# A change to a kernel

A Trainium2 kernel in Tile. Each change is traced through the code before it is run; then its result is given, and at the end why.

## The inputs

From the reference program:

~~~python
D_MODEL = 1024
BATCH = 1
SEQ = 256
DEPTH = 1
D_MIX = D_MODEL
ATTN_HEADS = 8
ATTN_HD = 64
ATTN_W = ATTN_HEADS * ATTN_HD
MOBA_BLOCK = 256
MOBA_TOPK = 3
Q_BLOCK = 128
REC_HEADS = 4
REC_DK = 128
REC_DV = 128
REC_W = REC_HEADS * REC_DK
REC_VW = REC_HEADS * REC_DV
REC_CHUNK = 64
PEER_HEADS = 8
PEER_NKEYS = 128
PEER_N = PEER_NKEYS * PEER_NKEYS
PEER_DKEY = 256
PEER_TOPK = 16
PEER_TOKEN_BLOCK = 128
NORM_EPS = 1e-6
IN_WIDTHS = [ATTN_W, ATTN_W, ATTN_W, REC_W, REC_W, REC_VW, REC_VW]
IN_COLS = sum(IN_WIDTHS)
IN_SPLITS = [int(c) for c in np.cumsum(IN_WIDTHS)[:-1]]
kernel_name = 'hymba_moba_hgrn2_peer_block'
_drawn_inputs = setup_inputs
def setup_inputs(seed: int = 0) -> dict:
    key = jax.random.key(seed)
    ks = jax.random.split(key, 12)
    nrm = jax.random.normal
    x = nrm(ks[0], (BATCH, SEQ, D_MODEL), jnp.float32)
    norm1_g = 1.0 + 0.05 * nrm(ks[1], (DEPTH, D_MODEL), jnp.float32)
    w_in = nrm(ks[2], (DEPTH, D_MODEL, IN_COLS), jnp.float32) * D_MODEL ** -0.5
    rec_lb_logits = 0.5 * nrm(ks[3], (DEPTH + 1, REC_W), jnp.float32)
    rec_norm_g = 1.0 + 0.05 * nrm(ks[4], (DEPTH, REC_VW), jnp.float32)
    w_out = nrm(ks[5], (DEPTH, D_MIX, D_MODEL), jnp.float32) * D_MIX ** -0.5
    norm2_g = 1.0 + 0.05 * nrm(ks[6], (DEPTH, D_MODEL), jnp.float32)
    peer_wq = nrm(ks[7], (DEPTH, D_MODEL, PEER_HEADS * PEER_DKEY), jnp.float32) * D_MODEL ** -0.5
    peer_subkeys = nrm(ks[8], (DEPTH, PEER_HEADS, 2, PEER_NKEYS, PEER_DKEY // 2), jnp.float32) * (PEER_DKEY // 2) ** -0.5
    peer_u = nrm(ks[9], (DEPTH, PEER_N, D_MODEL), jnp.float32) * D_MODEL ** -0.5
    peer_v = 0.1 * nrm(ks[10], (DEPTH, PEER_N, D_MODEL), jnp.float32)
    normf_g = 1.0 + 0.05 * nrm(ks[11], (D_MODEL,), jnp.float32)
    return {'x': x, 'norm1_g': norm1_g, 'w_in': w_in, 'rec_lb_logits': rec_lb_logits,
            'rec_norm_g': rec_norm_g, 'w_out': w_out, 'norm2_g': norm2_g, 'peer_wq': peer_wq,
            'peer_subkeys': peer_subkeys, 'peer_u': peer_u, 'peer_v': peer_v, 'normf_g': normf_g}
def setup_inputs(seed=0):
    import zlib
    import numpy as np
    out = dict(_drawn_inputs(seed))
    spreads = {}
    factors = {'rec_lb_logits': 2.678, 'rec_norm_g': 2.937, 'norm2_g': 4.997}
    for name, (base, spread) in spreads.items():
        noise = np.random.default_rng([zlib.crc32(name.encode()), seed]).standard_normal(out[name].shape)
        drawn = base * np.exp(spread * noise) if base else spread * noise
        out[name] = __import__('jax').numpy.asarray(drawn.astype(out[name].dtype))
    for name, factor in factors.items():
        out[name] = (out[name] * factor).astype(out[name].dtype)
    return out
~~~

## The kernel

This version passes the check below. Parts that the changes do not touch are left out, as marked.

~~~python
from contextlib import ExitStack
import numpy as np
import concourse.bass as bass
import concourse.tile as tile
from concourse import mybir
from concourse._compat import with_exitstack
F32 = mybir.dt.float32
F32R = mybir.dt.float32r
F16 = mybir.dt.float16
I32 = mybir.dt.int32
U32 = mybir.dt.uint32
AF = mybir.ActivationFunctionType
OP = mybir.AluOpType
AX = mybir.AxisListType
PSUM = bass.MemoryType.PSUM
T = 256
D = 1024
EPS = 1e-6
# ... lines 19 to 32 stand in the diff
    psH = ctx.enter_context(tc.tile_pool(name="psH", bufs=2, space=PSUM))
    psG = ctx.enter_context(tc.tile_pool(name="psG", bufs=2, space=PSUM))
    pre_cm = tc.tile_pool(name="pre", bufs=1)
    pre = pre_cm.__enter__()
    ctx.enter_context(tc.manual_schedule())
    def dump(name, ap):
        if name in dbg:
            nc.sync.dma_start(dbg[name], ap)
    def bank(pool, name):
        return pool.tile([128, 512], F32, name=name, tag=pool.name)
    units = ([w_in[i] for i in range(14)] + [w_out[i] for i in range(4)] + [wq[i] for i in range(8)]
             + [pu[i] for i in range(64)] + [pv[i] for i in range(64)])
# ... lines 45 to 75 stand in the diff
    nc.gpsimd.dma_start(recgt, bass.AP(tensor=recg.tensor, offset=recg.offset, ap=[[0, 128], [1, 512]]))
    ones = pre.tile([128, 128], F32)
    nc.gpsimd.memset(ones, 1.0)
    epst = perm.tile([128, 1], F32)
    nc.gpsimd.memset(epst, EPS)
    kp = pre.tile([128, 128], I32)
    nc.gpsimd.iota(kp, pattern=[[1, 128]], base=0, channel_multiplier=-1)
    negd = pre.tile([128, 384], F32)
    nc.gpsimd.iota(negd[:, 0:128], pattern=[[1, 128]], base=0, channel_multiplier=-1,
# ... lines 85 to 92 stand in the diff
    rowt = pre.tile([128, 32], I32)
    nc.gpsimd.iota(rowt, pattern=[[0, 32]], base=0, channel_multiplier=1)
    rmask = pre.tile([128, 16, 64], F32, tag="D", bufs=2)
    nc.gpsimd.memset(rmask, 1.0)
# ... lines 97 to 110 stand in the diff
        nc.scalar.activation(xTt, xTt, AF.Square)
# ... lines 112 to 126 stand in the diff
        lv = lo.rearrange("p (c n) -> p c n", c=8)
        for dc in range(8):
            nc.tensor.matmul(p, hv[:, dc], xh[:, dc], start=(dc == 0), stop=False)
            nc.tensor.matmul(p, hv[:, dc], xl[:, dc], start=False, stop=False)
        for dc in range(8):
            nc.tensor.matmul(p, lv[:, dc], xh[:, dc], start=False, stop=(dc == 7))
    def mm_row(s, j, acc, xh, xl):
        h, lo = HL.pop(s)
        hv = h.rearrange("p (c n) -> p c n", c=2)
        lv = lo.rearrange("p (c n) -> p c n", c=2)
        for w, terms in ((hv, (xh, xl)), (lv, (xh,))):
            for c in range(2):
                dc = 2 * j + c
                for tt in range(2):
                    for xx in terms:
# ... lines 142 to 170 stand in the diff
        nc.vector.tensor_scalar(m, negd, 0.0, NEG, op0=OP.is_gt, op1=OP.mult)
        nc.vector.tensor_add(negd, negd, m)
        nc.vector.tensor_single_scalar(rowt, rowt, 31, op=OP.bitwise_and)
        xo = pre.tile([128, 32], I32, name="xo")
        nc.vector.tensor_tensor(xo, rowt, colt, op=OP.bitwise_xor)
        gt = pre.tile([128, 32], I32, name="gt")
        nc.vector.tensor_tensor(gt, colt, rowt, op=OP.is_gt)
        nc.vector.tensor_tensor(eye, colt, rowt, op=OP.is_equal)
# ... lines 179 to 194 stand in the diff
    cum = pre.tile(B4, F32)
# ... lines 196 to 214 stand in the diff
        nc.scalar.activation(sg, qq[:, h], AF.Sigmoid)
        PS["sg", h] = sg
    def ev_q2(h):
        nc.vector.tensor_mul(qq[:, h], qq[:, h], PS.pop(("sg", h)))
    def scan():
        nc.vector.tensor_scalar(lf, lf, 0.0, None, op0=OP.min)
        f2 = "p a b -> p (a b)"
        nc.vector.tensor_tensor_scan(cum.rearrange(f2), rmask.rearrange(f2), lf.rearrange(f2), 0.0,
                                     op0=OP.mult, op1=OP.add)
        dump("cum", cum)
# ... lines 225 to 231 stand in the diff
        if m == 1:
            nc.vector.tensor_copy(tv[:, :, 0:1], kv[:, :, 0:1])
            nc.vector.tensor_mul(tv[:, :, 1:2], qv[:, :, 1:2], lv_view(ft, 1)[:, :, 1:2])
            return
# ... lines 236 to 244 stand in the diff
        p = bank(psG, "pl")
        PS["lv", m] = p
        pw = p[:, 0:256].rearrange("p (i h t) -> p i h t", i=2, h=4)
        for i in range(2):
            for j in range(4):
                c = slice(i * 128 + j * 32, i * 128 + j * 32 + 32)
                for h in range(4):
                    nc.tensor.matmul(pw[j * 32:j * 32 + 32, i, h], a[:, h, c], b[:, h, c], start=True, stop=True,
                                     tile_position=(0, j * 32))
    accv = acc.rearrange("p i h t -> p (i h) t")
    def small_sel(m):
        p = PS.pop(("lv", m))[:, 0:256].rearrange("p (g t) -> p g t", t=32)
        if m == 0:
            nc.vector.tensor_mul(accv, p, eye[:, None, :].to_broadcast([128, 8, 32]))
# ... lines 259 to 275 stand in the diff
        nc.vector.tensor_mul(tq, pr, qq)
        TT["k"], TT["q"], TT["e"] = tk, tq, e
    PD = {}
    def mid_mm():
        for i in range(2):
            PD[i] = bank(psA, "pD")
        t = TT[32]
# ... lines 283 to 293 left out
    def cross_scale():
# ... lines 295 to 297 left out
    def cross_mm():
# ... lines 299 to 303 left out
    def assemble():
        for i in range(2):
            pv_ = PD[i].rearrange("p (h t) -> p h t", h=4)
            for b in range(2):
                s0 = 64 * b
                nc.scalar.copy(ST[s0:s0 + 32, i, :, s0 + 32:s0 + 64], pv_[s0:s0 + 32, :, s0 + 32:s0 + 64])
            nc.scalar.copy(ST[0:64, i, :, 64:128], pv_[0:64, :, 64:128])
# ... lines 311 to 327 stand in the diff
            PS["o", tt] = p
            for h in range(4):
                c = slice(h * 128, h * 128 + 128)
                if tt == 0:
                    nc.tensor.matmul(p[:, c], ST[:, 0, h], vr[:, 0, c], start=True, stop=True)
                else:
                    nc.tensor.matmul(p[:, c], ST[:, 2, h], vr[:, 0, c], start=True, stop=False)
# ... lines 335 to 369 stand in the diff
    SB = perm.tile([128, 8, 384], F32, tag="hn")
    mx = pre.tile([128, 2, 8], F32)
    sm = pre.tile([128, 2, 8], F32)
    def ev_qa(j, ps):
        nc.vector.scalar_tensor_tensor(qa[:, j], ps[:, 0:T], 0.125, rbc, op0=OP.mult, op1=OP.mult)
    def ev_ka(j, ps):
        nc.vector.tensor_mul(ka[:, j], ps[:, 0:T], rbc)
    def att_s(tt, h0, n):
# ... lines 378 to 385 left out
    def att_bias(tt, h0, n):
# ... lines 387 to 393 left out
    def att_max(tt):
# ... lines 395 to 397 left out
    def att_exp(tt, h):
        c = slice(0, 128) if tt == 0 else slice(128, 384)
        nc.scalar.activation(SB[:, h, c], SB[:, h, c], AF.Exp, bias=mx[:, tt, h:h + 1],
                             accum_out=sm[:, tt, h:h + 1])
    PTs = []
    def att_tr(g):
        p = bank(psG, "pt2")
        pw = p.rearrange("p (c t) -> p c t", c=4)
# ... lines 406 to 413 left out
        if g % 2 == 0:
            PTs.append(pre.tile([128, 2, 4, 128], F32, name="PT", tag="tq", bufs=3))
# ... lines 416 to 418 left out
    def att_pv():
        for tt in range(2):
            p = bank(psG, "pv")
            PS["pv", tt] = p
            for h in range(8):
                c = slice(h * 64, h * 64 + 64)
                if tt == 0:
                    nc.tensor.matmul(p[:, c], pt_of(h), va[:, 0, c], start=True, stop=True)
                else:
# ... lines 428 to 485 stand in the diff
    st = {"last": 0, "acc": 0.0, "T": 0}
    def run_bg(s, budget):
        st["acc"] = min(st["acc"] + budget, 2 * budget)
        while bg and st["acc"] > 0 and s >= st["last"] + bg[0][1]:
            cost, _, f, a = bg.pop(0)
            f(*a)
            st["acc"] -= cost
            st["last"] = s
    def open_big():
        pre_cm.__exit__(None, None, None)
        bigp = ctx.enter_context(tc.tile_pool(name="bigp", bufs=1))
        big = bigp.tile([128, 128 - NA, T], F32, name="bigB")
        flat = big.rearrange("p c t -> p (c t)")
        PS["mid"] = tc.tile_pool(name="mid", bufs=1)
        mid = PS["mid"].__enter__()
        def cut(a, n, dt=F32):
            v = flat[:, (a - NA) * T:(a - NA + n) * T]
            return v if dt == F32 else v.bitcast(dt)
        PS["bigB"] = big
        PS["hg"] = cut(16, 8).rearrange("p (c t) -> p c t", c=8)
        PS["hgH"] = mid.tile([128, 8, T], F32R, name="hgH")
        PS["hgL"] = mid.tile([128, 8, T], F32R, name="hgL")
        PS["EQ"] = cut(64, 16, F16).rearrange("p (r n) -> p r n", r=2)
        PS["JC"] = cut(80, 4, F16).rearrange("p (g k j) -> p g k j", g=8, k=16)
        PS["jk"] = cut(48, 4)
        PS["rbc"] = cut(52, 1)
        PS["sk"] = cut(40, 8).rearrange("p (c n) -> p c n", c=16)
        PS["qp"] = cut(24, 16).rearrange("p (c t) -> p c t", c=16)
        PS["V"] = cut(84, 2).rearrange("p (i h c k) -> p i h c k", i=2, h=8, c=2)
        PS["IX"] = cut(86, 2, U32).rearrange("p (i h c k) -> p i h c k", i=2, h=8, c=2)
        PS["IXF"] = cut(88, 1, F16).rearrange("p (i h c k) -> p i h c k", i=2, h=8, c=2)
        PS["C"] = cut(90, 4).rearrange("p (i h k) -> p i h k", i=2, h=8)
        PS["SV"] = cut(94, 1).rearrange("p (i h k) -> p i h k", i=2, h=8)
        PS["PX"] = cut(95, 1, U32).rearrange("p (i h k) -> p i h k", i=2, h=8)
        PS["dec"] = cut(96, 8, F16).rearrange("p (r n) -> p r n", r=16)
        PS["I12"] = cut(104, 2).rearrange("p (r n) -> p r n", r=2)
        PS["S2"] = cut(106, 2).rearrange("p (r n) -> p r n", r=4)
        PS["SC"] = cut(112, 16).rearrange("p (i h c n) -> p i h c n", i=2, h=8, c=2)
    def open_a():
        PS["mid"].__exit__(None, None, None)
        ap = ctx.enter_context(tc.tile_pool(name="bigpa", bufs=1))
        PS["bigA"] = ap.tile([128, NA, T], F32, name="bigA")
    def chunk(c):
        return PS["bigA"][:, c] if c < NA else PS["bigB"][:, c - NA]
    def chunks(a, b):
        if a < min(b, NA):
            yield a, min(b, NA), PS["bigA"][:, a:min(b, NA)]
        if max(a, NA) < b:
# ... lines 534 to 553 stand in the diff
                       allow_small_or_imprecise_dtypes=True)
    HN = {}
    def norm2_b():
        for tt in range(2):
            nc.scalar.activation(PS["jk"], hT[:, tt], AF.Square, accum_out=ss2[:, tt:tt + 1])
        nc.scalar.activation(ss2, ss2, AF.Sqrt, bias=epst, scale=1.0 / D)
# ... lines 560 to 562 left out
        for tt in range(2):
# ... lines 564 to 567 left out
    def norm2_d(a):
        hg = PS["hg"]
        nc.vector.tensor_mul(hg[:, a:a + 4], hg[:, a:a + 4], PS["rbc"][:, None, :].to_broadcast([128, 4, T]))
# ... lines 571 to 574 left out
    def ev_qp(j, p):
# ... lines 576 to 582 left out
    def scores(h):
        p = bank(psG, "psc")
        pw = p.rearrange("p (i c n) -> p i c n", i=2, c=2)
        for tt in range(2):
# ... lines 587 to 598 left out
    RT = {}
    def routing():
# ... lines 601 to 651 left out
        def gates():
            sv = SV.rearrange("p i h k -> p (i h) k")
            nc.vector.tensor_sub(ge, sv, sv[:, :, 0:1].to_broadcast([128, 16, 16]))
            nc.scalar.activation(ge, ge, AF.Exp)
        def gates2():
            nc.vector.tensor_reduce(gs, ge, axis=AX.X, op=OP.add)
            nc.vector.reciprocal(gs, gs)
# ... lines 659 to 672 stand in the diff
                for r in range(2):
# ... lines 674 to 684 stand in the diff
                bg.append((0.7, 0, topk, (SV[:, tt, h], PX[:, tt, h], C[:, tt, h], PS["S2"][:, h % 4, 0:64])))
        bg.append((4.5, 0, decode, ()))
        bg.append((0.4, 0, gates, ()))
        for which in range(2):
            for tt in range(2):
                bg.append((2.2, 0, look1, (which, tt)))
                bg.append((2.2, 0, look2, (which, tt)))
                bg.append((1.5, 0, look3, (which, tt)))
# ... lines 693 to 716 stand in the diff
            C = st["C"]
            for a, b, v in chunks(0, C):
                nc.vector.tensor_mul(v[:, :, t0:t0 + 4], pw[:, a:b], v[:, :, t0:t0 + 4])
# ... lines 720 to 725 stand in the diff
        if t < T:
            nc.scalar.activation(big[:, t:T], p[:, t:T], AF.Gelu)
        if t > 0:
            tmp = wp.tile([128, T], F32, name="tmp", tag="wh")
            nc.scalar.activation(tmp[:, 0:t], p[:, 0:t], AF.Gelu)
            nc.vector.tensor_mul(big[:, 0:t], tmp[:, 0:t], big[:, 0:t])
        st["C"] = c + 1
    WS = {}
    def wsplit(c):
# ... lines 735 to 738 left out
        nc.scalar.copy(wh, chunk(c))
        nc.vector.tensor_sub(wl, chunk(c), wh.bitcast(F32))
        WS[c] = (wh, wl)
    def tail():
        pool = perm.tile([128, 3, D], F32, name="fin", tag="hn")
# ... lines 744 to 777 stand in the diff
            n = ORD[g]
            if n in ("f", "q", "qa", "ka"):
                p = bank(psH, "pp")
                mm_col(s, p[:, 0:T], XH, XL)
# ... lines 782 to 788 stand in the diff
                mm_row(s, j, PS[n], XH, XL)
        elif s < S_WQ:
# ... lines 791 to 818 stand in the diff
            wsplit(0)
            tail()
# ... lines 821 to 826 stand in the diff
            run_bg(s, 1.1)
# ... lines 828 to 836 stand in the diff
    X = np.asarray(x)[0]
    W = np.asarray(w_in)[0]
    qa, ka, va, qr, fr, ir, gr = [W[:, i * 512:(i + 1) * 512] for i in range(7)]
    def col(w):
        n = w.shape[1] // 256
# ... lines 842 to 849 stand in the diff
        "xT": c(X.T.reshape(8, 128, 256).transpose(1, 0, 2)),
        "x": c(X.reshape(2, 128, 1024).transpose(1, 0, 2)),
        "lbl": c(np.asarray(rec_lb_logits).reshape(2, 4, 128).transpose(2, 0, 1)),
        "recg": c(np.asarray(rec_norm_g).reshape(512)),
        "g1": c(np.asarray(norm1_g).reshape(8, 128).T),
        "g2": c(np.asarray(norm2_g).reshape(8, 128).T),
# ... lines 856 to 860 left out
def kernel(**inputs):
# ... lines 862 to 865 left out
    for name, a in layouts(**inputs).items():
        arrays["in_" + name] = a
        args.append(nc.dram_tensor("in_" + name, a.shape, mybir.dt.from_np(a.dtype), kind="ExternalInput").ap())
    args.append(nc.dram_tensor("out_0", (128, 2, D), F32, kind="ExternalOutput").ap())
# ... lines 870 to 874 left out
~~~

## The check

Each version is built for the chip and then run in the instruction-level simulator with its race detector on. The run must end, and the outputs must be finite and agree with the reference within bounds. A version can fail by a data race, a semaphore race, a deadlock, NaN or inf, wrong values, a read of memory that it has not written, or a refusal by the build. The simulator fills memory that was never written with NaN and refuses most reads of bytes that still belong to an earlier tile. Tile gives a tile its slot at its first write; tiles of one tag take their slots in the order in which the code first writes them, while other ready work may be reordered; a deadlock over slots is found when the kernel is built. The race detector takes semaphore waits and drains, with what follows from them, as order. Queue order serves between TensorE's matmuls and transposes, except in the row-tile case below; on another engine it does not order a compute instruction's write after an earlier compute instruction's read, whatever the distance. It also counts as data races, when nothing orders them, two engines on one PSUM bank and 32-partition quadrant, reads included; two matmuls from different row tiles of one tiling mode into one bank and quadrant; and two Pool instructions in which different Q7 cores both read or both write the same 16 partitions, the cores being counted from each operand's start partition. A wait on an engine's compute instruction covers its earlier compute instructions. Most reads of SBUF or PSUM bytes last written under another tensor's name are refused, padding included.

## Change 1, to the kernel above

~~~diff
--- before.py
+++ after.py
@@ -19,14 +19,15 @@
 NEG = -1e30
 GS = 1024.0
 NA = 16
+TAILN = 3
 @with_exitstack
 def block_kernel(ctx: ExitStack, tc: tile.TileContext, xT, x, lbl, recg, g1, g2, gf, skT,
                  w_in, w_out, wq, pu, pv, out, dbg=None, last_step=None):
     nc = tc.nc
     dbg = dbg or {}
     perm = ctx.enter_context(tc.tile_pool(name="perm", bufs=1))
-    rawp = ctx.enter_context(tc.tile_pool(name="rawp", bufs=3))
-    splp = ctx.enter_context(tc.tile_pool(name="splp", bufs=3))
+    rawp = ctx.enter_context(tc.tile_pool(name="rawp", bufs=4))
+    splp = ctx.enter_context(tc.tile_pool(name="splp", bufs=4))
     wp = ctx.enter_context(tc.tile_pool(name="wp", bufs=2))
     dram = ctx.enter_context(tc.tile_pool(name="dram", bufs=1, space=bass.MemoryType.DRAM))
     psA = ctx.enter_context(tc.tile_pool(name="psA", bufs=4, space=PSUM))
@@ -45,31 +46,31 @@
     S_OUT, S_WQ, S_U, S_V = 28, 36, 52, 180
     NS = 2 * len(units)
     raws, HL = {}, {}
-    def load(i):
-        if i < len(units):
-            r = rawp.tile([128, 2048], F32, name="raw")
-            raws[i] = r
-            nc.sync.dma_start(r, units[i])
+    def load(s):
+        if s < NS:
+            r = rawp.tile([128, 1024], F32, name="raw")
+            raws[s] = r
+            nc.sync.dma_start(r, units[s // 2][:, (s % 2) * 1024:(s % 2 + 1) * 1024])
     def split(s):
         if s >= NS:
             return
-        r = raws[s // 2][:, (s % 2) * 1024:(s % 2 + 1) * 1024]
+        r = raws.pop(s)
         h = splp.tile([128, 1024], F32R, name="sh")
         lo = splp.tile([128, 1024], F32R, name="sl")
         nc.scalar.copy(h, r)
         nc.vector.tensor_sub(lo, r, h.bitcast(F32))
         HL[s] = (h, lo)
-        if s % 2 == 1:
-            load(s // 2 + 3)
+        load(s + 4)
+    lbt = perm.tile([128, 2, 4], F32)
+    nc.scalar.dma_start(lbt, lbl)
+    g1t = perm.tile([128, 8], F32)
+    nc.scalar.dma_start(g1t, g1)
     xTt = pre.tile([128, 8, T], F32, tag="xt")
-    nc.sync.dma_start(xTt[:, 0:4], xT[:, 0:4])
-    nc.sync.dma_start(xTt[:, 4:8], xT[:, 4:8])
-    g1t = perm.tile([128, 8], F32)
-    nc.gpsimd.dma_start(g1t, g1)
-    for i in range(3):
+    nc.sync.dma_start(xTt[:, 0:2], xT[:, 0:2])
+    nc.sync.dma_start(xTt[:, 2:5], xT[:, 2:5])
+    nc.sync.dma_start(xTt[:, 5:8], xT[:, 5:8])
+    for i in range(4):
         load(i)
-    lbt = perm.tile([128, 2, 4], F32)
-    nc.gpsimd.dma_start(lbt, lbl)
     g2t = perm.tile([128, 8], F32)
     nc.gpsimd.dma_start(g2t, g2)
     recgt = pre.tile([128, 512], F32)
@@ -85,8 +86,8 @@
                    allow_small_or_imprecise_dtypes=True)
     nc.gpsimd.iota(negd[:, 128:384], pattern=[[1, 256]], base=-128, channel_multiplier=-1,
                    allow_small_or_imprecise_dtypes=True)
-    iota16 = perm.tile([128, 128], F16)
-    nc.gpsimd.iota(iota16, pattern=[[1, 128]], base=0, channel_multiplier=0,
+    iotaR = perm.tile([128, 128, 4], F16)
+    nc.gpsimd.iota(iotaR, pattern=[[1, 128], [0, 4]], base=0, channel_multiplier=0,
                    allow_small_or_imprecise_dtypes=True)
     colt = pre.tile([128, 32], I32)
     nc.gpsimd.iota(colt, pattern=[[1, 32]], base=0, channel_multiplier=0)
@@ -97,14 +98,26 @@
     nc.gpsimd.memset(rmask[:, :, 0:1], 0.0)
     ST = pre.tile([128, 3, 4, 128], F32)
     nc.gpsimd.memset(ST, 0.0)
-    xg = pre.tile([128, 8, T], F32, tag="b0")
+    lb = perm.tile([128, 4], F32)
+    oml = perm.tile([128, 4], F32)
+    lbm = perm.tile([128, 4], F32)
+    lbe = perm.tile([128, 2, 4], F32)
+    nc.vector.tensor_max(lbm, lbt[:, 0], lbt[:, 1])
+    nc.vector.tensor_sub(lbe, lbt, lbm[:, None, :].to_broadcast([128, 2, 4]))
+    nc.scalar.activation(lbe, lbe, AF.Exp)
     XH = pre.tile([128, 8, T], F32R)
     XL = pre.tile([128, 8, T], F32R)
-    for a in range(0, 8, 4):
-        for dc in range(a, a + 4):
-            nc.vector.tensor_scalar(xg[:, dc], xTt[:, dc], g1t[:, dc:dc + 1], None, op0=OP.mult)
-        nc.scalar.copy(XH[:, a:a + 4], xg[:, a:a + 4])
-        nc.vector.tensor_sub(XL[:, a:a + 4], xg[:, a:a + 4], XH[:, a:a + 4].bitcast(F32))
+    for dc in range(8):
+        g = g1t[:, dc:dc + 1]
+        nc.scalar.activation(XH[:, dc], xTt[:, dc], AF.Copy, scale=g)
+        nc.vector.scalar_tensor_tensor(XL[:, dc], xTt[:, dc], g, XH[:, dc].bitcast(F32), op0=OP.mult, op1=OP.subtract)
+        if dc == 1:
+            split(0)
+    def lower_bound():
+        nc.vector.tensor_add(lbm, lbe[:, 0], lbe[:, 1])
+        nc.vector.reciprocal(lbm, lbm)
+        nc.vector.tensor_mul(lb, lbe[:, 0], lbm)
+        nc.vector.tensor_scalar(oml, lb, -1.0, 1.0, op0=OP.mult, op1=OP.add)
     rbc = pre.tile([128, T], F32)
     rst = perm.tile([128, 2], F32)
     def norm1():
@@ -112,15 +125,14 @@
         p = bank(psG, "pn")
         for dc in range(8):
             nc.tensor.matmul(p[:, 0:T], ones, xTt[:, dc], start=(dc == 0), stop=(dc == 7))
-        p2 = bank(psG, "pn2")
+        nc.scalar.activation(rbc, p[:, 0:T], AF.Sqrt, bias=epst, scale=1.0 / D)
+        nc.vector.reciprocal(rbc, rbc)
+    def norm1_t():
+        p = bank(psG, "pn2")
         for tt in range(2):
-            for dc in range(8):
-                nc.tensor.matmul(p2[:, tt:tt + 1], xTt[:, dc, tt * 128:(tt + 1) * 128], ones[:, 0:1],
-                                 start=(dc == 0), stop=(dc == 7))
-        nc.scalar.activation(rbc, p[:, 0:T], AF.Sqrt, bias=epst, scale=1.0 / D)
-        nc.scalar.activation(rst, p2[:, 0:2], AF.Sqrt, bias=epst, scale=1.0 / D)
-        nc.vector.reciprocal(rbc, rbc)
-        nc.vector.reciprocal(rst, rst)
+            nc.tensor.transpose(p[:, tt * 128:(tt + 1) * 128], rbc[:, tt * 128:(tt + 1) * 128], ident)
+        for tt in range(2):
+            nc.scalar.copy(rst[:, tt:tt + 1], p[:, tt * 128:tt * 128 + 1])
     def mm_col(s, p, xh, xl):
         h, lo = HL.pop(s)
         hv = h.rearrange("p (c n) -> p c n", c=8)
@@ -142,29 +154,32 @@
                         nc.tensor.matmul(acc[tt], xx[:, dc, tt * 128:(tt + 1) * 128], w[:, c],
                                          start=(dc == 0 and w is hv and xx is xh),
                                          stop=(dc == 7 and w is lv))
-    def mm_acc(s, lh, ll, acc, first, last):
-        h, lo = HL.pop(s)
+    def mm_acc(items, acc, after=None):
+        hl = [HL.pop(it[0]) for it in items]
         for tt in range(2):
-            a = lh[:, tt * 128:(tt + 1) * 128]
-            b = ll[:, tt * 128:(tt + 1) * 128]
-            for dh in range(2):
-                c = slice(dh * 512, dh * 512 + 512)
-                nc.tensor.matmul(acc[2 * tt + dh], a, h[:, c], start=first, stop=False)
-            for dh in range(2):
-                c = slice(dh * 512, dh * 512 + 512)
-                nc.tensor.matmul(acc[2 * tt + dh], b, h[:, c], start=False, stop=False)
-            for dh in range(2):
-                c = slice(dh * 512, dh * 512 + 512)
-                nc.tensor.matmul(acc[2 * tt + dh], a, lo[:, c], start=False, stop=last)
-    hooks = {}
+            for (s, lh, ll, first, last), (h, lo) in zip(items, hl):
+                a = lh[:, tt * 128:(tt + 1) * 128]
+                b = ll[:, tt * 128:(tt + 1) * 128]
+                for dh in range(2):
+                    c = slice(dh * 512, dh * 512 + 512)
+                    nc.tensor.matmul(acc[2 * tt + dh], a, h[:, c], start=first, stop=False)
+                for dh in range(2):
+                    c = slice(dh * 512, dh * 512 + 512)
+                    nc.tensor.matmul(acc[2 * tt + dh], b, h[:, c], start=False, stop=False)
+                for dh in range(2):
+                    c = slice(dh * 512, dh * 512 + 512)
+                    nc.tensor.matmul(acc[2 * tt + dh], a, lo[:, c], start=False, stop=last)
+            if after:
+                after(tt)
+    early, hooks = {}, {}
+    def ev(s, f, *a):
+        early.setdefault(s, []).append((f, a))
     def at(s, f, *a):
         hooks.setdefault(s, []).append((f, a))
     PS = {}
     ident = perm.tile([128, 128], F32)
     eye = pre.tile([128, 32], F32)
     lvl = pre.tile([128, 5, 32], I32)
-    lb = perm.tile([128, 4], F32)
-    oml = perm.tile([128, 4], F32)
     def consts():
         nc.vector.tensor_scalar(ident, kp, 0.0, None, op0=OP.is_equal)
         m = pre.tile([128, 384], F32, name="cm", tag="D", bufs=2)
@@ -179,16 +194,6 @@
         nc.vector.tensor_tensor(xo, xo, gt, op=OP.mult)
         for i in range(5):
             nc.vector.tensor_scalar(lvl[:, i], xo, float(2 ** i), None, op0=OP.is_ge)
-    def lower_bound():
-        m = perm.tile([128, 4], F32, name="lbm")
-        e = perm.tile([128, 2, 4], F32, name="lbe")
-        nc.vector.tensor_max(m, lbt[:, 0], lbt[:, 1])
-        nc.vector.tensor_sub(e, lbt, m[:, None, :].to_broadcast([128, 2, 4]))
-        nc.scalar.activation(e, e, AF.Exp)
-        nc.vector.tensor_add(m, e[:, 0], e[:, 1])
-        nc.vector.reciprocal(m, m)
-        nc.vector.tensor_mul(lb, e[:, 0], m)
-        nc.vector.tensor_scalar(oml, lb, -1.0, 1.0, op0=OP.mult, op1=OP.add)
     B4 = [128, 4, T]
     ft = pre.tile(B4, F32)
     lf = pre.tile(B4, F32)
@@ -196,19 +201,18 @@
     kk = pre.tile(B4, F32)
     qq = pre.tile(B4, F32)
     vr = pre.tile([128, 2, 512], F32)
-    gg = pre.tile([128, 2, 512], F32)
     mix = pre.tile([128, 2, D], F32)
-    MH = pre.tile([128, 8, T], F32R, tag="b0")
+    MH = pre.tile([128, 8, T], F32R)
     ML = pre.tile([128, 8, T], F32R, tag="xt")
     acc = pre.tile([128, 2, 4, 32], F32)
     def ev_f(h):
         nc.vector.tensor_mul(ft[:, h], PS.pop(h)[:, 0:T], rbc)
         nc.scalar.activation(ft[:, h], ft[:, h], AF.Sigmoid)
-    def gate_f():
-        for h in range(4):
-            nc.scalar.activation(ft[:, h], ft[:, h], AF.Identity, bias=lb[:, h:h + 1], scale=oml[:, h:h + 1])
+    def gate_f(h):
+        nc.vector.tensor_scalar(ft[:, h], ft[:, h], oml[:, h:h + 1], lb[:, h:h + 1], op0=OP.mult, op1=OP.add)
+    def gate_l():
         nc.scalar.activation(lf, ft, AF.Ln)
-        nc.scalar.activation(kk, ft, AF.Identity, bias=ones[:, 0:1], scale=-1.0)
+        nc.vector.tensor_scalar(kk, ft, -1.0, 1.0, op0=OP.mult, op1=OP.add)
     def ev_q(h):
         nc.vector.tensor_mul(qq[:, h], PS.pop(4 + h)[:, 0:T], rbc)
         sg = pre.tile([128, T], F32, name="sg", bufs=2)
@@ -225,7 +229,7 @@
     TT = {}
     def lv_view(ap, m):
         return ap.rearrange("p h (n w) -> p (h n) w", w=2 * m)
-    def lv_build(m):
+    def lv_build0(m):
         t = pre.tile(B4, F32, name="tq", bufs=3)
         TT[m] = t
         tv, kv, qv = lv_view(t, m), lv_view(kk, m), lv_view(qq, m)
@@ -236,9 +240,13 @@
         d = pre.tile(B4, F32, name="dd", tag="D", bufs=2)
         dv, cv = lv_view(d, m), lv_view(cum, m)
         nb = 4 * T // (2 * m)
-        nc.vector.tensor_sub(dv, cv, cv[:, :, m - 1:m].to_broadcast([128, nb, 2 * m]))
+        nc.gpsimd.tensor_sub(dv, cv, cv[:, :, m - 1:m].to_broadcast([128, nb, 2 * m]))
         nc.scalar.activation(dv[:, :, 0:m], dv[:, :, 0:m], AF.Exp, scale=-1.0)
         nc.scalar.activation(dv[:, :, m:2 * m], dv[:, :, m:2 * m], AF.Exp)
+        TT[m, "d"] = d
+    def lv_build(m):
+        t, d = TT[m], TT[m, "d"]
+        dv, tv, kv, qv = lv_view(d, m), lv_view(t, m), lv_view(kk, m), lv_view(qq, m)
         nc.vector.tensor_mul(tv[:, :, 0:m], dv[:, :, 0:m], kv[:, :, 0:m])
         nc.vector.tensor_mul(tv[:, :, m:2 * m], dv[:, :, m:2 * m], qv[:, :, m:2 * m])
     def small_mm(m, a, b):
@@ -259,17 +267,20 @@
         else:
             i = {1: 0, 2: 1, 4: 2, 8: 3, 16: 4}[m]
             nc.vector.copy_predicated(accv, lvl[:, i][:, None, :].to_broadcast([128, 8, 32]), p)
-    def big_build():
+    def big_build0():
         ce = cum.rearrange("p h (n w) -> p (h n) w", w=64)
         d = pre.tile(B4, F32, name="dd", tag="D", bufs=2)
         dv = d.rearrange("p h (n w) -> p (h n) w", w=64)
-        nc.vector.tensor_sub(dv, cum.rearrange("p h (n w) -> p (h n) w", w=64),
+        nc.gpsimd.tensor_sub(dv, cum.rearrange("p h (n w) -> p (h n) w", w=64),
                              ce[:, :, 63:64].to_broadcast([128, 16, 64]))
         nc.scalar.activation(d, d, AF.Exp, scale=-1.0)
         e = pre.tile([128, 16], F32, name="etot")
         nc.scalar.activation(e, ce[:, :, 63], AF.Exp)
         pr = pre.tile(B4, F32, name="dd2", tag="D", bufs=2)
         nc.scalar.activation(pr, cum, AF.Exp)
+        TT["big"] = d, pr, e
+    def big_build():
+        d, pr, e = TT["big"]
         tk = pre.tile(B4, F32, name="tk", tag="tq", bufs=3)
         tq = pre.tile(B4, F32, name="tqq", tag="tq", bufs=3)
         nc.vector.tensor_mul(tk, d, kk)
@@ -311,17 +322,18 @@
             for j in range(4):
                 nc.gpsimd.tensor_copy(ST[j * 32:j * 32 + 32, i, :, j * 32:j * 32 + 32],
                                       acc[j * 32:j * 32 + 32, i])
+    def assemble2():
         nc.scalar.copy(ST[:, 2], PD[2].rearrange("p (h t) -> p h t", h=4))
         dump("ST", ST)
     def ev_row(dst, accs):
         for tt in range(2):
             nc.scalar.activation(dst[:, tt], accs[tt], AF.Identity, scale=rst[:, tt:tt + 1])
-    def ev_g():
-        for tt in range(2):
-            sg = pre.tile([128, 512], F32, name="sgg", bufs=2)
-            nc.scalar.activation(sg, PS["g"][tt], AF.Sigmoid, scale=rst[:, tt:tt + 1])
-            nc.vector.scalar_tensor_tensor(gg[:, tt], PS["g"][tt], rst[:, tt:tt + 1], sg, op0=OP.mult, op1=OP.mult)
-            nc.vector.tensor_mul(gg[:, tt], gg[:, tt], recgt)
+    def ev_g(tt):
+        sg = pre.tile([128, 512], F32, name="sgg", bufs=2)
+        nc.scalar.activation(sg, PS["g"][tt], AF.Sigmoid, scale=rst[:, tt:tt + 1])
+        nc.vector.tensor_mul(oo[:, tt], oo[:, tt], sg)
+        nc.vector.scalar_tensor_tensor(mix[:, tt, 512:1024], PS["g"][tt], rst[:, tt:tt + 1], oo[:, tt],
+                                       op0=OP.mult, op1=OP.mult)
     def rec_o():
         for tt in range(2):
             p = bank(psG, "po")
@@ -335,35 +347,31 @@
                     nc.tensor.matmul(p[:, c], ST[:, 1, h], vr[:, 1, c], start=False, stop=True)
     oss = pre.tile([128, 2, 4], F32)
     oo = pre.tile([128, 2, 512], F32)
-    def rec_ss():
-        for tt in range(2):
-            nc.scalar.copy(oo[:, tt], PS.pop(("o", tt)))
-            jk = pre.tile([128, 512], F32, name="jk", tag="sgg", bufs=2)
-            nc.vector.tensor_mul(jk, oo[:, tt], oo[:, tt])
-            nc.vector.tensor_reduce(oss[:, tt], jk.rearrange("p (h d) -> p h d", h=4), axis=AX.X, op=OP.add)
+    def rec_ss(tt):
+        nc.scalar.copy(oo[:, tt], PS.pop(("o", tt)))
+        jk = pre.tile([128, 512], F32, name="jk", tag="sgg", bufs=2)
+        nc.vector.tensor_mul(jk, oo[:, tt], oo[:, tt])
+        nc.vector.tensor_reduce(oss[:, tt], jk.rearrange("p (h d) -> p h d", h=4), axis=AX.X, op=OP.add)
     def rec_r():
         nc.scalar.activation(oss, oss, AF.Sqrt, bias=epst, scale=1.0 / 128)
         nc.vector.reciprocal(oss, oss)
-    def rec_mix():
-        for tt in range(2):
-            for h in range(4):
-                c = slice(h * 128, h * 128 + 128)
-                nc.vector.scalar_tensor_tensor(mix[:, tt, 512 + h * 128:640 + h * 128], oo[:, tt, c],
-                                               oss[:, tt, h:h + 1], gg[:, tt, c], op0=OP.mult, op1=OP.mult)
-    def mixT(part):
-        for tt in range(2):
-            p = bank(psG, "pt")
-            pw = p.rearrange("p (c t) -> p c t", c=4)
-            for c in range(4):
-                k0 = part * 512 + c * 128
-                nc.tensor.transpose(pw[:, c], mix[:, tt, k0:k0 + 128], ident)
-            PS["mt", tt] = pw
-    def mixT_ev(part):
-        for tt in range(2):
-            pw = PS.pop(("mt", tt))
-            a = (slice(None), slice(part * 4, part * 4 + 4), slice(tt * 128, tt * 128 + 128))
-            nc.scalar.copy(MH[a], pw)
-            nc.vector.tensor_sub(ML[a], pw, MH[a].bitcast(F32))
+    def rec_mix(tt):
+        for h in range(4):
+            c = slice(h * 128, h * 128 + 128)
+            nc.vector.scalar_tensor_tensor(oo[:, tt, c], oo[:, tt, c], oss[:, tt, h:h + 1], recgt[:, c],
+                                           op0=OP.mult, op1=OP.mult)
+    def mixT(part, tt):
+        p = bank(psG, "pt")
+        pw = p.rearrange("p (c t) -> p c t", c=4)
+        for c in range(4):
+            k0 = part * 512 + c * 128
+            nc.tensor.transpose(pw[:, c], mix[:, tt, k0:k0 + 128], ident)
+        PS["mt", tt] = pw
+    def mixT_ev(part, tt):
+        pw = PS.pop(("mt", tt))
+        a = (slice(None), slice(part * 4, part * 4 + 4), slice(tt * 128, tt * 128 + 128))
+        nc.scalar.copy(MH[a], pw)
+        nc.vector.tensor_sub(ML[a], pw, MH[a].bitcast(F32))
     qa = pre.tile(B4, F32)
     ka = pre.tile(B4, F32)
     va = pre.tile([128, 2, 512], F32)
@@ -428,58 +436,66 @@
                     for kt in range(2):
                         nc.tensor.matmul(p[:, c], pt_of(8 + 2 * h + kt), va[:, kt, c], start=(kt == 0),
                                          stop=(kt == 1))
-    def att_norm():
-        nc.vector.reciprocal(sm, sm)
-        for tt in range(2):
+    def att_norm(tt):
+            nc.vector.reciprocal(sm[:, tt], sm[:, tt])
             nc.vector.tensor_mul(mix[:, tt, 0:512].rearrange("p (h d) -> p h d", h=8),
                                  PS.pop(("pv", tt)).rearrange("p (h d) -> p h d", h=8),
                                  sm[:, tt, :, None].to_broadcast([128, 8, 64]))
-    at(0, norm1)
+    at(0, lower_bound)
     at(0, consts)
-    at(0, lower_bound)
+    at(1, norm1)
+    at(6, norm1_t)
     for h in range(4):
-        at(h + 1, ev_f, h)
-        at(h + 5, ev_q, h)
-        at(h + 6, ev_q2, h)
-    at(6, gate_f)
-    at(7, scan)
-    at(10, small_mm, 0, kk, qq)
-    for i, m in enumerate((1, 2, 4, 8, 16)):
+        ev(max(h + 1, 2), ev_f, h)
+        at(h + 2, gate_f, h)
+        ev(h + 5, ev_q, h)
+        at(h + 5, ev_q2, h)
+    at(8, gate_l)
+    at(9, scan)
+    at(9, lv_build0, 1)
+    at(9, small_mm, 0, kk, qq)
+    LV = (1, 2, 4, 8, 16, 32)
+    for i, m in enumerate(LV[1:]):
+        at(9 + i, lv_build0, m)
         at(10 + i, lv_build, m)
-        at(11 + i, lambda m=m: small_mm(m, TT[m], TT[m]))
-        at(11 + i, small_sel, (0, 1, 2, 4, 8)[i])
-    at(15, lv_build, 32)
-    at(16, small_sel, 16)
-    at(16, big_build)
-    at(17, mid_mm)
-    at(17, cross_scale)
-    at(18, cross_mm)
-    at(18, assemble)
+    for i, m in enumerate(LV[:5]):
+        at(10 + i, lambda m=m: small_mm(m, TT[m], TT[m]))
+        at(10 + i, small_sel, (0, 1, 2, 4, 8)[i])
+    at(15, small_sel, 16)
+    at(14, big_build0)
+    at(15, big_build)
+    at(16, mid_mm)
+    at(16, cross_scale)
+    at(17, cross_mm)
+    at(17, assemble)
+    at(18, assemble2)
     s_parts = [(0, 0, 4), (0, 1, 4), (1, 0, 2), (1, 1, 2), (1, 4, 2), (1, 5, 2)]
     for i in range(0, 6, 2):
         for a in s_parts[i:i + 2]:
-            at(18 + i // 2, att_s, *a)
-            at(19 + i // 2, att_bias, *a)
-    at(20, att_max, 0)
-    at(21, att_max, 1)
+            at(17 + i // 2, att_s, *a)
+            at(18 + i // 2, att_bias, *a)
+    at(19, att_max, 0)
+    at(20, att_max, 1)
     for h in range(8):
-        at(22, att_exp, 0, h)
-        at(22 + h // 4, att_exp, 1, h)
-    at(20, lambda: ev_row(vr, PS["i"]))
-    at(21, rec_o)
-    at(22, rec_ss)
+        at(20 + h // 4, att_exp, 0, h)
+        at(21 + h // 3, att_exp, 1, h)
+    ev(20, lambda: ev_row(vr, PS["i"]))
+    at(20, rec_o)
+    at(21, rec_ss, 0)
+    at(21, rec_ss, 1)
+    at(24, rec_r)
     for g in range(6):
-        at(23 + g // 2, att_tr, g)
-    at(24, ev_g)
-    at(24, rec_r)
-    at(25, rec_mix)
-    at(26, mixT, 1)
-    at(27, mixT_ev, 1)
-    at(28, lambda: ev_row(va, PS["v"]))
-    at(29, att_pv)
-    at(30, att_norm)
-    at(30, mixT, 0)
-    at(31, mixT_ev, 0)
+        at(22 + g // 2, att_tr, g)
+    ev(24, lambda: ev_row(va, PS["v"]))
+    at(25, att_pv)
+    for tt in range(2):
+        at(26, att_norm, tt)
+        at(25 + tt, rec_mix, tt)
+        at(27, mixT, 0, tt)
+        ev(28, mixT_ev, 0, tt)
+        ev(28, ev_g, tt)
+        at(29, mixT, 1, tt)
+        ev(30, mixT_ev, 1, tt)
     hT = perm.tile([128, 2, D], F32, tag="hslot")
     nc.gpsimd.dma_start(hT, x)
     bg = []
@@ -534,20 +550,22 @@
             yield max(a, NA), b, PS["bigB"][:, max(a, NA) - NA:b - NA]
     ss2 = perm.tile([128, 2], F32)
     h_keep = dram.tile([128, 2, D], F32)
-    def norm2():
+    def norm2(tt):
         hg, hgH, hgL = PS["hg"], PS["hgH"], PS["hgL"]
-        for tt in range(2):
-            for dh in range(2):
-                c = slice(dh * 512, dh * 512 + 512)
-                nc.vector.tensor_add(hT[:, tt, c], PS["w"][2 * tt + dh], hT[:, tt, c])
-                p = bank(psG if dh else psH, "pt3")
-                pw = p.rearrange("p (c t) -> p c t", c=4)
-                for k in range(4):
-                    nc.tensor.transpose(pw[:, k], hT[:, tt, dh * 512 + k * 128:dh * 512 + (k + 1) * 128], ident)
-                a = (slice(None), slice(dh * 4, dh * 4 + 4), slice(tt * 128, tt * 128 + 128))
-                nc.vector.tensor_mul(hg[a], pw, g2t[:, dh * 4:dh * 4 + 4, None].to_broadcast([128, 4, 128]))
-                nc.scalar.copy(hgH[a], hg[a])
-                nc.vector.tensor_sub(hgL[a], hg[a], hgH[a].bitcast(F32))
+        blk = []
+        for dh in range(2):
+            c = slice(dh * 512, dh * 512 + 512)
+            nc.vector.tensor_add(hT[:, tt, c], PS["w"][2 * tt + dh], hT[:, tt, c])
+        for dh in range(2):
+            p = bank(psG if dh else psH, "pt3")
+            pw = p.rearrange("p (c t) -> p c t", c=4)
+            for k in range(4):
+                nc.tensor.transpose(pw[:, k], hT[:, tt, dh * 512 + k * 128:dh * 512 + (k + 1) * 128], ident)
+            a = (slice(None), slice(dh * 4, dh * 4 + 4), slice(tt * 128, tt * 128 + 128))
+            nc.vector.tensor_mul(hg[a], pw, g2t[:, dh * 4:dh * 4 + 4, None].to_broadcast([128, 4, 128]))
+            nc.scalar.copy(hgH[a], hg[a])
+            nc.vector.tensor_sub(hgL[a], hg[a], hgH[a].bitcast(F32))
+    def norm2_s():
         nc.gpsimd.dma_start(h_keep, hT)
         nc.gpsimd.dma_start(PS["sk"], skT)
         nc.gpsimd.iota(PS["JC"], pattern=[[0, 8], [0, 16], [1, 16]], base=0, channel_multiplier=0,
@@ -659,14 +677,11 @@
             nc.vector.tensor_scalar(gs, gs, GS, None, op0=OP.mult)
             nc.vector.tensor_mul(ge, ge, gs[:, :, None].to_broadcast([128, 16, 16]))
         def slots():
-            rt = perm.tile([128, 2560], F32, name="rt", tag="hslot")
-            RT["rt"] = rt
-            RT["i"] = rt[:, 0:512].rearrange("p (r t) -> p r t", r=2)
-            RT["g"] = rt[:, 512:768]
-            RT["lo"] = rt[:, 768:1024]
+            rt = perm.tile([128, 4096], F16, name="rt", tag="hslot")
+            RT["i"] = rt[:, 0:512]
+            RT["gh"], RT["gl"] = rt[:, 512:768], rt[:, 768:1024]
             for q in range(2):
-                RT["oh", q] = rt[:, 1024 + 768 * q:1792 + 768 * q].bitcast(F16).rearrange(
-                    "p (k r n) -> p k r n", k=4, r=3)
+                RT["oh", q] = rt[:, 1024 + 1536 * q:2560 + 1536 * q].rearrange("p (r n k) -> p r n k", r=3, k=4)
             p = bank(psG, "psl")
             p2 = bank(psG, "psl2")
             for tt in range(2):
@@ -674,11 +689,9 @@
                     nc.tensor.transpose(p[:, r * 256 + tt * 128:r * 256 + tt * 128 + 128],
                                         PS["I12"][:, r, tt * 128:(tt + 1) * 128], ident)
                 nc.tensor.transpose(p2[:, tt * 128:tt * 128 + 128], gm[:, tt * 128:(tt + 1) * 128], ident)
-            nc.scalar.copy(rt[:, 0:512], p)
-            nc.scalar.copy(RT["g"], p2[:, 0:256])
-            g16 = RT["oh", 0].rearrange("p k r n -> p (k r n)")[:, 0:256]
-            nc.scalar.copy(g16, RT["g"])
-            nc.vector.tensor_sub(RT["lo"], RT["g"], g16)
+            nc.scalar.copy(RT["i"], p)
+            nc.scalar.copy(RT["gh"], p2[:, 0:256])
+            nc.vector.tensor_sub(RT["gl"], p2[:, 0:256], RT["gh"])
         for tt in range(2):
             bg.append((1.0, 0, cand, (tt,)))
             for h in range(8):
@@ -693,24 +706,8 @@
         bg.append((1.0, 0, gates2, ()))
         bg.append((0.4, 1, slots, ()))
         for q in range(66):
-            bg.append((1.85, 1 if q < 3 else 0, group, (q,)))
+            bg.append((2.05, 1 if q < 3 else 0, group, (q,)))
     def group(q):
-        if q < 64:
-            oh = RT["oh", q % 2]
-            for k in range(4):
-                t = 4 * q + k
-                i1, i2 = RT["i"][:, 0, t:t + 1], RT["i"][:, 1, t:t + 1]
-                nc.vector.tensor_scalar(oh[:, k, 0], iota16, i1, RT["g"][:, t:t + 1], op0=OP.is_equal, op1=OP.mult)
-                nc.vector.tensor_scalar(oh[:, k, 1], iota16, i1, RT["lo"][:, t:t + 1], op0=OP.is_equal, op1=OP.mult)
-                nc.vector.tensor_scalar(oh[:, k, 2], iota16, i2, None, op0=OP.is_equal)
-        if 0 <= q - 1 < 64:
-            oh = RT["oh", (q - 1) % 2]
-            p = bank(psG, "pg")
-            PS["G", q - 1] = p
-            pw = p.rearrange("p (k n) -> p k n", k=4)
-            for k in range(4):
-                nc.tensor.matmul(pw[:, k], oh[:, k, 0], oh[:, k, 2], start=True, stop=False)
-                nc.tensor.matmul(pw[:, k], oh[:, k, 1], oh[:, k, 2], start=False, stop=True)
         if 0 <= q - 2 < 64:
             pw = PS.pop(("G", q - 2)).rearrange("p (k n) -> p n k", k=4)
             t0 = 4 * (q - 2)
@@ -720,6 +717,23 @@
             for a, b, v in chunks(C, 128):
                 nc.scalar.copy(v[:, :, t0:t0 + 4], pw[:, a:b])
             st["T"] = t0 + 4
+        if 0 <= q - 1 < 64:
+            oh = RT["oh", (q - 1) % 2]
+            p = bank(psA, "pg")
+            PS["G", q - 1] = p
+            pw = p.rearrange("p (k n) -> p k n", k=4)
+            for k in range(4):
+                nc.tensor.matmul(pw[:, k], oh[:, 0, :, k], oh[:, 2, :, k], start=True, stop=False)
+                nc.tensor.matmul(pw[:, k], oh[:, 1, :, k], oh[:, 2, :, k], start=False, stop=True)
+        if q < 64:
+            oh = RT["oh", q % 2]
+            t = slice(4 * q, 4 * q + 4)
+            def bc(v):
+                return v[:, None, :].to_broadcast([128, 128, 4])
+            nc.vector.tensor_tensor(oh[:, 0], iotaR, bc(RT["i"][:, 4 * q:4 * q + 4]), op=OP.is_equal)
+            nc.vector.tensor_tensor(oh[:, 2], iotaR, bc(RT["i"][:, 256 + 4 * q:260 + 4 * q]), op=OP.is_equal)
+            nc.vector.tensor_tensor(oh[:, 1], oh[:, 0], bc(RT["gl"][:, t]), op=OP.mult)
+            nc.vector.tensor_tensor(oh[:, 0], oh[:, 0], bc(RT["gh"][:, t]), op=OP.mult)
     def act(c, p):
         assert c < 64 or RT
         big, t = chunk(c), st["T"]
@@ -744,34 +758,36 @@
         HN["fin"] = pool
         nc.gpsimd.dma_start(pool[:, 0:2], h_keep)
         nc.gpsimd.dma_start(pool[:, 2], bass.AP(tensor=gf.tensor, offset=gf.offset, ap=[[0, 128], [1, D]]))
-    def finish():
+    def finish(tt):
         y, gft = HN["fin"][:, 0:2], HN["fin"][:, 2]
-        for tt in range(2):
-            for dh in range(2):
-                c = slice(dh * 512, dh * 512 + 512)
-                nc.vector.scalar_tensor_tensor(y[:, tt, c], PS["y"][2 * tt + dh], 1.0 / GS, y[:, tt, c],
-                                               op0=OP.mult, op1=OP.add)
-            jk = PS["bigA"][:, 0:4].rearrange("p a b -> p (a b)")
-            nc.scalar.activation(jk, y[:, tt], AF.Square, accum_out=ss2[:, tt:tt + 1])
-            nc.scalar.activation(ss2[:, tt:tt + 1], ss2[:, tt:tt + 1], AF.Sqrt, bias=epst, scale=1.0 / D)
-            nc.vector.reciprocal(ss2[:, tt:tt + 1], ss2[:, tt:tt + 1])
-            for dh in range(2):
-                c = slice(dh * 512, dh * 512 + 512)
-                nc.vector.scalar_tensor_tensor(y[:, tt, c], y[:, tt, c], ss2[:, tt:tt + 1], gft[:, c],
-                                               op0=OP.mult, op1=OP.mult)
-                nc.sync.dma_start(out[:, tt, c], y[:, tt, c])
-    at(S_WQ - 1, open_big)
-    at(S_WQ - 1, norm2)
+        for dh in range(2):
+            c = slice(dh * 512, dh * 512 + 512)
+            nc.vector.scalar_tensor_tensor(y[:, tt, c], PS["y"][2 * tt + dh], 1.0 / GS, y[:, tt, c],
+                                           op0=OP.mult, op1=OP.add)
+        jk = PS["bigA"][:, 0:4].rearrange("p a b -> p (a b)")
+        r = ss2[:, tt:tt + 1]
+        nc.scalar.activation(jk, y[:, tt], AF.Square, accum_out=r)
+        nc.scalar.activation(r, r, AF.Sqrt, bias=epst, scale=1.0 / D)
+        nc.vector.reciprocal(r, r)
+        for dh in range(2):
+            c = slice(dh * 512, dh * 512 + 512)
+            nc.vector.scalar_tensor_tensor(y[:, tt, c], y[:, tt, c], r, gft[:, c], op0=OP.mult, op1=OP.mult)
+            nc.sync.dma_start(out[:, tt, c], y[:, tt, c])
     at(S_WQ, norm2_b)
     at(S_WQ, norm2_c)
     at(S_WQ + 1, norm2_d, 0)
     at(S_WQ + 2, norm2_d, 4)
     for h in range(8):
         at(S_WQ + 2 + 2 * h, scores, h)
-    split(0)
-    split(1)
-    ORD = ["f", "q", "qa", "ka", "i", "g", "v"]
-    KC = [4, 5, 6, 7, 0, 1, 2, 3]
+    LEAD = 3
+    pos = {"split": 1, "pe": -1}
+    def splits(upto):
+        while pos["split"] <= min(upto, pos["pe"] + 4):
+            split(pos["split"])
+            pos["split"] += 1
+    splits(2)
+    ORD = ["f", "q", "qa", "ka", "i", "v", "g"]
+    KC = range(8)
     def pe(s):
         if s < S_OUT:
             g, j = divmod(s, 4)
@@ -782,7 +798,7 @@
                 if n in ("f", "q"):
                     PS[s] = p
                 else:
-                    at(s + 1, ev_qa if n == "qa" else ev_ka, j, p)
+                    ev(s + 1, ev_qa if n == "qa" else ev_ka, j, p)
             else:
                 if j == 0:
                     PS[n] = [bank(psA, "pa") for _ in range(2)]
@@ -791,28 +807,41 @@
             j = s - S_OUT
             if j == 0:
                 PS["w"] = [bank(psA, "pw") for _ in range(4)]
-            mm_acc(s, MH[:, KC[j]], ML[:, KC[j]], PS["w"], j == 0, j == 7)
+            def item(k):
+                return S_OUT + k, MH[:, k], ML[:, k], k == 0, k == 7
+            if j < 8 - TAILN:
+                mm_acc([item(j)], PS["w"])
+            elif j == 7:
+                def after(tt):
+                    if tt == 0:
+                        open_big()
+                    norm2(tt)
+                mm_acc([item(k) for k in range(8 - TAILN, 8)], PS["w"], after)
+                norm2_s()
         elif s < S_U:
             p = bank(psH, "pq")
             mm_col(s, p[:, 0:T], PS["hgH"], PS["hgL"])
-            hooks.setdefault(s + 1, []).insert(0, (ev_qp, (s - S_WQ, p)))
+            ev(s + 1, ev_qp, s - S_WQ, p)
         elif s < S_V:
             p = bank(psH, "pu")
             mm_col(s, p[:, 0:T], HN["H"], HN["L"])
-            hooks.setdefault(s + 1, []).insert(0, (act, (s - S_U, p)))
+            ev(s + 1, act, s - S_U, p)
         else:
             c = s - S_V
             if c == 0:
                 PS["y"] = [bank(psA, "py") for _ in range(4)]
-            mm_acc(s, *WS.pop(c), PS["y"], c == 0, c == 127)
+            if c < 127:
+                mm_acc([(s, *WS.pop(c), c == 0, False)], PS["y"])
+            else:
+                mm_acc([(s, *WS.pop(c), False, True)], PS["y"], finish)
     end = NS if last_step is None else last_step
     for s in range(end):
-        split(s + 2)
         if s == S_U:
             open_a()
+        for f, a in early.pop(s, []):
+            f(*a)
+        splits(s + LEAD)
         if s == S_V:
-            f, a = hooks[s].pop(0)
-            f(*a)
             while bg:
                 _, _, f, a = bg.pop(0)
                 f(*a)
@@ -821,6 +850,10 @@
         if s >= S_V:
             wsplit(s - S_V + 1)
         pe(s)
+        if not S_WQ - TAILN <= s < S_WQ - 1:
+            pos["pe"] = s
+        if s == S_WQ - 1:
+            splits(s + LEAD)
         for f, a in hooks.pop(s, []):
             f(*a)
         if S_WQ + 2 < s < S_U:
@@ -828,9 +861,9 @@
         elif S_U <= s < S_V:
             run_bg(s, 1.3)
             if not bg and "done" not in st:
-                st["done"] = s
-    if end == NS:
-        finish()
+                st["done"] = s - S_U
+    if dbg is not None and "done" in st:
+        print("routing done at", st["done"])
 def layouts(x, norm1_g, w_in, rec_lb_logits, rec_norm_g, w_out, norm2_g, peer_wq, peer_subkeys,
             peer_u, peer_v, normf_g):
     c = np.ascontiguousarray
@@ -842,8 +875,8 @@
         return w.reshape(8, 128, n, 2, 128).transpose(2, 1, 3, 0, 4).reshape(n, 128, 2048)
     def row(w):
         return w.reshape(2, 4, 128, 512).transpose(0, 2, 1, 3).reshape(2, 128, 2048)
-    wi = np.concatenate([col(fr), col(qr), col(qa), col(ka), row(ir), row(gr), row(va)], axis=0)
-    wo = np.asarray(w_out)[0].reshape(4, 2, 128, 1024).transpose(0, 2, 1, 3).reshape(4, 128, 2048)[[2, 3, 0, 1]]
+    wi = np.concatenate([col(fr), col(qr), col(qa), col(ka), row(ir), row(va), row(gr)], axis=0)
+    wo = np.asarray(w_out)[0].reshape(4, 2, 128, 1024).transpose(0, 2, 1, 3).reshape(4, 128, 2048)
     pu = np.asarray(peer_u)[0].reshape(128, 64, 2, 8, 128).transpose(1, 4, 2, 3, 0).reshape(64, 128, 2048)
     pv = np.asarray(peer_v)[0].reshape(128, 64, 2, 1024).transpose(1, 0, 2, 3).reshape(64, 128, 2048)
     return {
~~~

### Trace

**1. The hunks.**
- Pools: `rawp` and `splp` go to 4 slots. A raw tile is now [128,1024] F32 per step, and `load(s)` is called per step.
- Setup: the lbt/g1t loads move to the scalar queue, and xT comes in three DMAs. `iotaR` [128,128,4] F16 replaces `iota16`. XH/XL are built per dc with an AF.Copy that has a pointer scale, and `split(0)` sits inside that loop.
- norm1: rst now comes from a transpose of rbc.
- `mm_acc` takes items and a callback. An `early` table runs before `pe`.
- Recurrence: `lv_build0` and `big_build0` subtract on Pool, and gate_f moves to VectorE. gg is gone, and oo is normalised in place.
- The hooks move and the weights are reordered (i, v, g; w_out natural with KC = range(8)).
- norm2 is per tt, and `open_big` runs inside `mm_acc` at s=35.
- Routing: `rt` is F16 [128,4096], group is reordered, and pg goes to psA.
- finish is per tt inside the last `mm_acc`.

**2. Raw and split slots.** `split(0)` is traced at dc=1, after loads 0..3, and it calls load(4) into slot 0 after reading it. `splits(2)` makes 1 and 2, capped at -1+4=3. At s=0, `splits(3)` makes 3, so slots 0..3 are full. pe(0) pops 0 and pos becomes 0. At s=1 the cap is 4, so split 4 takes slot 0 after its matmuls.
Tail: s=33 and s=34 do not move pos (it stays 32), so the cap is 36. Splits 33, 34, 35 and 36 fill four slots, and pe(35) consumes 33..35. Only then does pos become 35, and 37 and 38 are made. No split overruns a live slot.

**3. Space.** rawp goes 24576→16384 and splp 24576→32768, so the sum is equal. `hslot` goes 10240→8192 and iota grows by 768. pre drops gg's 4096, while b0 is replaced by MH of the same size. The total falls.

**4. norm1 and gates.** Does ev_f(0) find rbc? norm1 is a hook at s=1, and ev_f(0) and ev_f(1) run early at 2. pe(0) and pe(1) hold both psH banks, and pe(2) allocates after those evictions. The in-place Square follows the XH/XL reads of xTt, and Tile tracks that write after read. rbc is the same on all partitions, since `ones` sums over them, so column 0 of each transposed block is the token's value. norm1_t at 6 needs ident (hook 0), and rst is first read at 20.
lb and oml are written at hook 0 and gate_f(0) runs at 2. The two pointer scalars share F32.

**5. Levels.** At 9: scan, lv_build0(1), small_mm(0), lv_build0(2). At 10: lv_build(2), lv_build0(4), small_mm(1), small_sel(0).
Tag D has two slots. rmask's last read is scan, before the first dd; each dd is read in the step after it is written. At 14, lv_build(32) precedes big_build0 in hook order, so dd and dd2 can take both slots.
Tag tq in first-write order begins 1, 2, 4, 8, 16, 32, tk, tqq. tk reuses 8's slot and tqq reuses 16's (read by small_mm(16) at 14). TT[32] survives for mid_mm at 16.
psG: lv0 at 9, lv1 at 10, and lv0 is released in 10 before lv2 at 11. The Pool subtractions touch SBUF only.

**6. PSUM around 16–30.** psA: i takes two banks at 16 and PD[0..1] two. `assemble` releases those at 17. i is released early at 20, before v; v early at 24, before g; g early at 28, before the four pw banks.
PD[2]'s allocation (cross_mm) and the pool of att_s are left out. `assemble2` now comes after the first two att_s calls; whether they share banks with PD[2] cannot be told. Its copy reads only what cross_mm wrote, so that dependency alone would not close a cycle.
psG: rec_o at 20 → rec_ss at 21, att_tr at 22..24, att_pv at 25, att_norm at 26, mixT(0) at 27, evicted early at 28, mixT(1) at 29, evicted early at 30.

**7. Attention and mix values.** exp for tt=1: heads 0–2 at 21, 3–5 at 22, 6–7 at 23. By `pt_of(8 + 2 * h + kt)`, g=2,3 (at 23) need heads 0–3 and g=4,5 (at 24) heads 4–7. All are ready.
oo is o·oss·recg at 25/26, then at 28 ·sg and ·(g·rst): the old product. mixT(1) at 29 follows. MH chunks 0–3 are written before pe(28), and 4–7 at 30 before pe(32). The host's w_out order drops [2,3,0,1] together with KC. `ORD` and `wi` swap v and g alike.

**8. open_big inside the last w_out step.** At s=35, `after(0)` exits `pre`, allocates bigB and mid, and norm2(0) writes hg. The tt=1 matmuls then read MH/ML[:, 5..7, 128:256] from the closed pool. Are those bytes overwritten?
ML has tag xt. If pre lays its tags out in creation order, ML is at offset 0. hg is `cut(16, 8)`, also offset 0, with the same [8,256] layout. norm2(0) writes columns 0:128 of each chunk, and the later reads take columns 128:256: disjoint. MH would lie near 78–86 KB, beyond hg's 8 KB and below mid at 114688.
By ordering: a tile release depends on all its accessors. If these later matmuls count, hg's write waits for them. TensorE has the tt=0 transposes ahead of them, which need only hT and the pt3 banks (two psH, two psG over both tt), not bigB. No runtime cycle closes. Whether the builder accepts a tile read traced after its pool exits, or finds a slot cycle in manual order, the printed lines do not show. This remains the main doubt.

**9. Routing.** rt holds 512+256+256+2·1536 = 4096 F16, which is 8192 bytes, equal to hT. Index values ≤127 are exact in F16, and gl is the residual of gh.
group(q): q-2's bank is popped, matmuls for q-1 read oh[(q-1)%2], then q is built into oh[q%2], last read by the matmuls traced in group(q-1). q=0 only builds; q=65 only evacuates 63. The [128,128,4] broadcasts match, and `oh[:, 0, :, k]` is a legal stride of 4. Each k's start=True is followed directly by its own accumulate on disjoint columns, so a cleared bit does not hurt finished columns.
pg in psA: pw is read out in norm2, and bg is drained at S_V before py is allocated.
act at early s+1 still precedes run_bg(s+1); costs before slots are unchanged, so `assert c < 64 or RT` keeps its margin.

**10. Finish.** c=127 carries the callback. y banks 0,1 are stopped before finish(0), and banks 2,3 are separate. jk uses bigA chunks 0–3, whose wsplit reads are long past.

**11. AF.Copy with pointer scale.** ACTIVATE takes scale as a [128,1] operand. XH is the rounded product and XL its remainder; the pair is consistent.

**12. Weighing.** Values, rotation and banks close on the printed lines. The riskiest access is the tt=1 read of MH/ML after `pre_cm.__exit__`. It is closed by the release depending on all accessors and by columns 128:256 standing apart from hg's 0:128. A build-time slot deadlock there would be the most likely failure, with assemble2's delay second. The forecast is a pass.

Verdict before the run: it passes the check (chance of passing: 66 in 100).

### Result

The version passed the check.

## Why change 1 passed

A near version deadlocked:

~~~text
DeadlockException: Deadlock detected!
Tile sh_1588 (needed by I-1590, InstTensorCopy from kernel.py::60) is waiting for a slot of tag 'sh' (without tag= or offset=, a tile's tag is its name) of pool 'splp' (bufs=4); all of that tag's slots are held by sh_1528, sh_1546, sh_1564, sh_1582.
Tile raw_1592 (needed by I-1593, InstDMACopy from kernel.py::53) is waiting for a slot of tag 'raw' (without tag= or offset=, a tile's tag is its name) of pool 'rawp' (bufs=4); all of that tag's slots are held by raw_1532, raw_1550, raw_1568, raw_1586.
If the tiles on a line above must be live at the same time, raise bufs= for their tag or give some of them another tag.
[cut]
~~~

From that version to this one:

~~~diff
--- before.py
+++ after.py
@@ -781,6 +781,10 @@
         at(S_WQ + 2 + 2 * h, scores, h)
     LEAD = 3
-    split(1)
-    split(2)
+    pos = {"split": 1, "pe": -1}
+    def splits(upto):
+        while pos["split"] <= min(upto, pos["pe"] + 4):
+            split(pos["split"])
+            pos["split"] += 1
+    splits(2)
     ORD = ["f", "q", "qa", "ka", "i", "v", "g"]
     KC = range(8)
@@ -837,5 +841,5 @@
         for f, a in early.pop(s, []):
             f(*a)
-        split(s + LEAD)
+        splits(s + LEAD)
         if s == S_V:
             while bg:
@@ -847,4 +851,8 @@
             wsplit(s - S_V + 1)
         pe(s)
+        if not S_WQ - TAILN <= s < S_WQ - 1:
+            pos["pe"] = s
+        if s == S_WQ - 1:
+            splits(s + LEAD)
         for f, a in hooks.pop(s, []):
             f(*a)
~~~

The risk is the delayed w_out tail. With `TAILN = 3`, `pe(33)` and `pe(34)` issue nothing; `pe(35)` pops `HL` 33, 34 and 35 in one `mm_acc`. `splp` has four slots per tag.

The near version called `split(s + LEAD)` unconditionally. At s=33 it made split 36, so `sh` held 33 to 36. At s=34 it made split 37, whose `nc.scalar.copy(h, r)` needs slot 33. That slot is freed only by the matmuls of `pe(35)`: the tt=1 ones stand on TensorE behind `norm2(0)`'s transposes, which wait for VectorE's `tensor_add`, and that stands behind split 37's `tensor_sub`, which waits for the blocked copy.

The message fits. `sh_1528`, `sh_1546`, `sh_1564` are 18 ids apart, and so is `sh_1582`; a step's 12 matmuls explain that gap. `sh_1588` follows by 6, so no matmuls lie between. They are likely splits 33 to 37. `raw_1592` is then likely `load(41)`, waiting for raw 37, which only the blocked split 37 reads.

Here `min(upto, pos["pe"] + 4)` with `if not S_WQ - TAILN <= s < S_WQ - 1` keeps `pos["pe"]` at 32, so the cap is 36. After `pe(35)`, `splits(s + LEAD)` makes 37 and 38. The rule, that a wait for a slot closes a cycle when all of the tag's slots are held by tiles whose readers come later and each of those readers itself stands behind the waiting instruction by engine order or data, comes from the message and the code. A deadlock found in the build leaves no program.

On a chip. No chip run of this version is shown, and a pass in the simulator leaves that open.

The trace in hindsight. The forecast was right. Step 2 decided it: `pos` stays at 32, the cap is 36, four slots are full, and 37 and 38 follow `pe(35)`. That is exactly what the near version lacked. Step 12 ranked another place as riskiest, the `MH`/`ML` reads after `pre_cm.__exit__`; it did not name the split tail.

The result settles step 8's doubt: the builder accepts those reads, and neither a slot cycle nor a race was reported. It also settles step 6's doubt about `assemble2`, which rested on left-out lines. Step 8's layout of `pre`, "in creation order", was a stated guess; the result does not confirm it.

To carry over. When consumers of a rotating pool are batched into a later step, count the tiles allocated before the batch issues and check that the prefetch is capped at the pool's slots in manual order.
